# A change to a kernel

A Trainium2 kernel in raw Bass. Each change is traced through the code before it is run; then its result is given, and at the end why.

## The inputs

From the reference program:

~~~python
D_MODEL = 1024
BATCH = 1
SEQ = 512
DEPTH = 1
DEC_BATCH = 1
DEC_SEQ = 512
PAST_LEN = 128
GRID_W = 64
EPS = 1e-6
SSD_HEAD_DIM = 64
D_INNER = D_MODEL // 2
SSD_HEADS = D_INNER // SSD_HEAD_DIM
SSD_GROUPS = 2
SSD_STATE = 64
SSD_CHUNK = 128
CONV_W = 4
CONV_LEFT = (CONV_W - 1) // 2
CONV_CH = D_INNER + 2 * SSD_GROUPS * SSD_STATE
DT_MIN = 0.001
DT_MAX = 0.1
NA_HEADS = 4
NA_HEAD_DIM = D_MODEL // 16
NA_WIDTH = NA_HEADS * NA_HEAD_DIM
NA_MAX_KH = 8
NA_KW = 16
POOL_WINDOWS = (2, 4, 8, 16)
POOL_GROUPS = 4
POOL_WIDTH = D_MODEL - D_INNER - NA_WIDTH
POOL_GROUP_DIM = POOL_WIDTH // POOL_GROUPS
D_MIX = D_INNER + NA_WIDTH + POOL_WIDTH
D_IN = D_INNER + CONV_CH + 2 * SSD_HEADS + 3 * NA_WIDTH + POOL_WIDTH
SPLIT_POINTS = (D_INNER, D_INNER + CONV_CH, D_INNER + CONV_CH + 2 * SSD_HEADS, D_INNER + CONV_CH + 2 * SSD_HEADS + NA_WIDTH, D_INNER + CONV_CH + 2 * SSD_HEADS + 2 * NA_WIDTH, D_INNER + CONV_CH + 2 * SSD_HEADS + 3 * NA_WIDTH)
N_MEM = 256
~~~

The reference program's inputs, by name, type and shape:

~~~text
x_prompt: float32 [1, 512, 1024]
x_sample: float32 [1, 512, 1024]
mem_prompt: float32 [1, 256, 1024]
mem_sample: float32 [1, 256, 1024]
norm_mix: float32 [1, 1024]
w_in: float32 [1, 1024, 2320]
conv_w: float32 [1, 4, 768]
conv_b: float32 [1, 768]
dt_bias: float32 [1, 2, 8]
a_log: float32 [1, 2, 8]
d_skip: float32 [1, 8]
ssd_norm: float32 [1, 512]
na_q_norm: float32 [1, 64]
na_k_norm: float32 [1, 64]
na_rpb: float32 [1, 4, 15, 31]
pool_w: float32 [1, 4, 64, 64]
pool_scale: float32 [1, 256]
w_out: float32 [1, 1024, 1024]
norm_xa: float32 [1, 1024]
norm_mem: float32 [1, 1024]
w_xq: float32 [1, 1024, 512]
w_xkv: float32 [1, 1024, 1024]
xq_norm: float32 [1, 128]
xk_norm: float32 [1, 128]
w_xo: float32 [1, 512, 1024]
norm_ffn: float32 [1, 1024]
w_router_group: float32 [1, 1024, 4]
b_router_group: float32 [1, 4]
w_router_expert: float32 [1, 1024, 32]
b_router_expert: float32 [1, 32]
w_e_gate: float32 [1, 32, 1024, 256]
w_e_up: float32 [1, 32, 1024, 256]
w_e_down: float32 [1, 32, 256, 1024]
~~~

## The kernel

This version passes the check below. Parts that the changes do not touch are left out, as marked.

~~~python
from contextlib import ExitStack
import concourse.bass as bass
import numpy as np
from concourse import mybir
F32 = mybir.dt.float32
F32R = mybir.dt.float32r
F16 = mybir.dt.float16
BF16 = mybir.dt.bfloat16
I32 = mybir.dt.int32
U32 = mybir.dt.uint32
ALU = mybir.AluOpType
ACT = mybir.ActivationFunctionType
AX_X = mybir.AxisListType.X
P = 128
D = 1024
KT = D // P
SEQS = 2
T = 512
TPS = T // P
NT = SEQS * TPS
EPS = 1e-6
NEG = -1e30
SSD_H, SSD_P, SSD_G, SSD_N = 8, 64, 2, 64
D_INNER = SSD_H * SSD_P
CONV_W = 4
# ... lines 26 to 32 left out
NG, EPG, NE = 4, 8, 32
# ... lines 34 to 36 left out
U_QK, U_V, U_BCU, U_XS, U_Z = range(5)
# ... lines 38 to 45 left out
def timeline():
    tl = []
    def mixed(main, *others):
        for group in spread(main, *others):
            tl.extend(group)
    def spread(main, *others):
        n, out = len(main), []
        for i, step in enumerate(main):
            out.append(list(step if isinstance(step, list) else [step]))
# ... lines 55 to 58 left out
    def quarters(u):
        return [("w", u, q) for q in range(4)]
    for s in range(SEQS):
        t0 = s * TPS
        u0 = 5 * s
        tiles = range(t0, t0 + TPS)
        if s == 0:
            tl += [("norm", "mix", 0), ("w", U_QK, 0), ("norm", "mix", 1), ("w", U_QK, 1), ("hT", "mix", 0),
                   ("norm", "mix", 2), ("w", U_QK, 2), ("hT", "mix", 1), ("norm", "mix", 3), ("w", U_QK, 3),
                   ("hT", "mix", 2)]
        *heads, last = lagged("qk", tiles)
        heads = spread(heads, quarters(u0 + U_V))
        if s == 0:
            heads[0].insert(1, ("hT", "mix", 3))
            heads[0].append(("init",))
        dtv = [[("dtp", s)] + last, [("vc", s, 0)], [("dtt", s), ("vt", s, 0), ("vc", s, 1)], [("vt", s, 1)]]
        main = heads + spread(dtv, quarters(u0 + U_BCU))
        mixed(main, ssd_groups(s - 1)[:-1] if s else [])
        conv, conv_t, u, u_t, na1, na2, nav = ([(kind, s, m) for m in range(n)] for kind, n in (
            ("conv", 6), ("convT", 5), ("u", 2), ("uT", 2), ("na1", 4), ("na2", 4), ("nav", 4)))
        st, nxt = ("mix", range(t0 + TPS, t0 + 2 * TPS)) if s == 0 else ("mem", range(4))
        z, norm, h_t = [("z", "z", i) for i in tiles], [("norm", st, i) for i in nxt], [("hT", st, i) for i in nxt]
# ... lines 81 to 91 stand in the diff
    main = spread(heads, quarters(U_MV))
    mv, mix_t = [("mv", "mv", i) for i in range(4)], [("mixT", "out", i) for i in range(NT)]
    main += spread([[mv[0]] + last, [mv[1], mix_t[0]], [mv[2], mix_t[1]], [mv[3], mix_t[2]]], quarters(U_OUT0),
                   [("xld", i) for i in range(TPS)])
    main += spread([[("out", "out", i, 0)] + ([mix_t[3]] if i == 0 else []) for i in range(TPS)], quarters(U_OUT1))
    mixed(main, ssd_groups(1))
    tl += [("xld", i) for i in range(TPS, NT)]
    for i in range(TPS):
        tl += [("out", "out", i, 1), mix_t[TPS + i]]
    tl += [("out", "out", i, 0) for i in range(TPS, NT)]
# ... lines 102 to 127 stand in the diff
    for i in tiles:
        out.append([("hn1", st, i)] + ([("hn3", st, i - 1)] if i > tiles[0] else []) + [("hn2", st, i)])
    return out + [[("hn3", st, tiles[-1])]]
def ssd_groups(s):
    dec, x, y, yn, out = ([(kind, s, c) for c in range(TPS)] for kind in ("sdec", "xdt", "sy", "yn", "sout"))
# ... lines 133 to 139 stand in the diff
    if kind == "conv" or kind in ("vc", "vt", "dtp", "z", "mv", "hn1", "dt", "sback", "sout", "router", "dtt", "out", "rank", "place"):
        return 1
    if kind == "hn3":
        return 1
    if kind == "u":
# ... lines 145 to 149 left out
    if kind == "hT":
# ... lines 151 to 153 left out
    if kind == "sy":
        return 4 if step[2] < TPS - 1 else 3
    if kind == "na1" or kind == "xs1":
        return 2
    if kind == "na2":
        return 2 if step[2] < 3 else 1
    if kind == "nav":
        return 1
    if kind == "xs2":
        return 2
    if kind == "xav":
        return 1
    if kind == "xo":
        return 2
    return 0
UNIT_OF = {"qk": U_QK, "z": U_Z, "mk": U_MK, "mv": U_MV, "xq": U_XQ}
class Plan:
    def __init__(self):
        self.tl = timeline()
        self.place = {}
        self.nth = {}
        seen = {}
        for step in self.tl:
# ... lines 177 to 190 left out
        for step in self.tl:
            if step[0] == "w":
                self.raws.append(step)
            elif step[0] == "norm" and step[1] in ("mix", "mem"):
                self.raws.append(step)
            elif step[0] == "mixT":
                self.raws.append(step)
        self.loads = [x for x in self.tl if x[0] == "xld" or x in self.raws]
        at = {x: k for k, x in enumerate(self.tl)}
        def freed(x):
            return at["hT", x[1], x[2]] if x[0] == "norm" else at[x]
        self.raw_at, self.raw_before, self.last_in = {}, {}, {}
        landed = [0] * N_PLACES
        for x in self.raws:
            late = x[0] == "w" and x[1] >= U_XQ
            if x[:2] == ("norm", "mix") and x[2] < TPS:
# ... lines 207 to 213 left out
            landed[p] += 16 if x[0] == "norm" else 32
            self.raw_at[x] = p, landed[p]
        self.ht = [x for x in self.tl if (x[0] == "hT" and x[1] != "ffn") or x[0] == "mixT"]
        self.ht_no = {x: i for i, x in enumerate(self.ht)}
        self.hs = [x for x in self.tl if x[0] == "hT" or x[0] == "mixT"]
        self.hs_no = {x: i for i, x in enumerate(self.hs)}
    def own_release(self, step, j):
        kind = step[0]
        if kind == "hT" and step[1] != "ffn":
            hs = [x for x in self.tl if (x[0] == "hT" and x[1] != "ffn") or x[0] == "mixT"]
# ... lines 224 to 226 left out
        if kind == "conv":
# ... lines 228 to 230 left out
        if kind == "xo":
            return "x2", 2 * self.nth[step] + j + 1
        if kind == "hn1":
            return "hnorm", self.nth[step] + 1
        if kind == "xav":
            return "o_low", self.nth[step] + 1
        return None
    def unit_last(self, u):
        if u < 10:
            s, k = divmod(u, 5)
            t = s * TPS + TPS - 1
            return {U_QK: ("hn1", "qk", t), U_V: ("vc", s, 1), U_BCU: ("u", s, 1), U_XS: ("conv", s, 3),
                    U_Z: ("z", "z", t)}[k]
        return {U_MK: ("hn1", "mk", 3), U_MV: ("mv", "mv", 3), U_OUT0: ("out", "out", NT - 1, 0),
                U_OUT1: ("out", "out", NT - 1, 1), U_XQ: ("hn1", "xq", NT - 1), U_XO: ("xo", NT - 1)}[u]
    def ht_last(self, use):
        st, i = use[1], use[2]
        return {"mix": ("z", "z", i), "mem": ("mv", "mv", i), "out": ("out", "out", i, 1), "xa": ("hn1", "xq", i)}[st]
def encoder_layer(nc, dram, out):
    plan = Plan()
    TL = plan.tl
    ctx = ExitStack()
    with ctx:
# ... lines 254 to 298 left out
        zg = carve(D_INNER)
# ... lines 300 to 305 left out
        gain = sb("gain", [P, D])
# ... lines 307 to 321 left out
        y1 = sb("y1", [P, D_INNER])
# ... lines 323 to 362 left out
        dec = sm("dec", [P, 2, SSD_H, P])
# ... lines 364 to 379 left out
        hf = sb("hf", [P, KT, P])
# ... lines 381 to 403 left out
        decays = [dec, nc.alloc_sbuf_tensor_at("dec1", [P, 2, SSD_H, P], F32, offset=at["prob"])]
        oneh_p = nc.alloc_sbuf_tensor_at("oneh_p", [P, 2 * NT, P], BF16, offset=at["raw0"])
        idv = nc.alloc_sbuf_tensor_at("idv", [P, 2, NT, 2, NE], BF16, offset=at["y1"])
# ... lines 407 to 543 left out
        gain_ld = {st: sem(f"gain_ld_{st}") for st in ("mix", "mem", "ffn")}
# ... lines 545 to 551 left out
        z_ld = sem("z_ld")
        u_win = sem("u_win")
# ... lines 554 to 566 left out
        y_done = sem("y_done")
# ... lines 568 to 579 left out
        def pb(step, j=0):
            return bank[plan.place[step, j] % N_BANKS]
        def wait_full(eng, step, j=0):
            n = plan.place[step, j]
            eng.wait_ge(full[n % N_BANKS], n // N_BANKS + 1)
        def wait_released(eng, step, j=0):
            own = plan.own_release(step, j)
            if own:
                eng.wait_ge(named[own[0]], own[1])
            else:
                n = plan.place[step, j]
                eng.wait_ge(free[n % N_BANKS], plan.free_no[step, j])
        def take(pe, step, j=0):
# ... lines 593 to 596 left out
        def is_full(step, j=0):
            return full[plan.place[step, j] % N_BANKS]
        def is_free(step, j=0):
            return free[plan.place[step, j] % N_BANKS]
# ... lines 601 to 605 left out
        def wait_raw_used(eng, step):
            if step[0] == "w":
                eng.wait_ge(w_low, 1 + nth(*step))
            elif step[0] == "norm":
                wait_full(eng, ("hT",) + step[1:], 1)
# ... lines 611 to 619 left out
        def nth(*step):
            return plan.nth[step]
# ... lines 622 to 642 left out
        def decayed(pool, s, dr, c, per_head, heads):
            if dr:
                if (s, c) != (0, TPS - 1):
                    prev = ("sback", s, c + 1) if c < TPS - 1 else ("sy", s - 1, TPS - 2)
                    wait_full(pool, prev, 3 if prev[0] == "sy" else 0)
            else:
                prev = ("sy", s, c - 1) if c else ("sback", s, 1)
                wait_full(pool, prev, 3 if prev[0] == "sy" else 0)
# ... lines 651 to 677 left out
        def _(sp):
# ... lines 679 to 687 left out
            for step in plan.loads:
                if step[0] == "xld":
                    i = step[1]
                    if i == 0:
                        wait_released(sp, ("nav", 1, 3))
# ... lines 693 to 741 left out
                if step == ("w", U_QK, 0):
                    sp.dma_start(gain[:, :], row(dram["norm_mix"], D)).then_inc(gain_ld["mix"], 16)
# ... lines 744 to 755 left out
            def load_down(n):
                if n == 0:
                    wait_full(sp, ("xs1", NT - 1), 1)
                    wait_released(sp, ("xs1", NT - 1), 1)
                elif n == 1:
                    wait_full(sp, ("xav", NT - 1))
                elif n == 2:
                    wait_full(sp, ("router", NT - 1))
# ... lines 764 to 768 left out
            wait_full(sp, ("hn1", "xq", NT - 1))
# ... lines 770 to 792 left out
        def _(pe):
# ... lines 794 to 834 left out
            for step in TL:
# ... lines 836 to 840 left out
                if kind == "hT":
# ... lines 842 to 844 left out
                    else:
                        pe.wait_ge(xn_done, 1 + nth("norm", st, i))
# ... lines 847 to 886 left out
                elif kind == "convT" and step[2] <= 4:
                    s, m = step[1], step[2]
                    pe.wait_ge(conv_out, 1 + nth("conv", s, m))
# ... lines 890 to 897 left out
                elif kind == "uT":
                    m = step[2]
                    pe.wait_ge(u_win, 1 + nth(*step))
# ... lines 901 to 922 left out
                elif kind == "sdec":
                    s, c = step[1], step[2]
                    tok = slice(c * P, (c + 1) * P)
                    pe.wait_ge(conv_out, 1 + max(nth("conv", s, 4), nth("conv", s, 5)))
# ... lines 927 to 940 left out
                elif kind == "sy":
                    s, c = step[1], step[2]
                    tok = slice(c * P, (c + 1) * P)
                    if c:
                        wait_released(pe, ("sy", s, c - 1), 3)
                    else:
                        pe.wait_ge(sf_done, s + 1)
                    if c < TPS - 1:
                        wait_released(pe, ("sback", s, c + 1))
# ... lines 950 to 975 left out
                elif kind == "na1":
                    s, m = step[1], step[2]
                    for i in range(s * TPS, s * TPS + TPS):
                        wait_released(pe, ("hn3", "qk", i))
# ... lines 980 to 1010 left out
                elif kind == "nav":
                    s, m = step[1], step[2]
                    for half in range(2 if m < 3 else 1):
                        wait_released(pe, ("na2", s, m), half)
# ... lines 1015 to 1044 left out
                elif kind == "xs1":
                    i = step[1]
                    s = i // TPS
                    wait_released(pe, ("hn3", "xq", i))
                    if i == 0:
                        wait_released(pe, ("hn3", "mk", 3))
# ... lines 1051 to 1057 left out
                elif kind == "xs2":
# ... lines 1059 to 1066 left out
                elif kind == "xav":
                    i = step[1]
                    s = i // TPS
                    for half in range(2):
                        wait_released(pe, ("xs2", i), half)
# ... lines 1072 to 1079 left out
                elif kind == "xo":
# ... lines 1081 to 1091 left out
                elif kind == "router":
                    i = step[1]
                    for half in range(2):
                        wait_released(pe, ("hT", "ffn", i), half)
                    pe.wait_ge(router_g, 1)
                    b = take(pe, step)
                    for k in range(KT):
                        last = pe.matmul(b[:, 0:NL], hf[:, k, :], router_w[:, k, :], start=k == 0,
                                         stop=k == KT - 1)
                    last.then_inc(is_full(step), 1)
                elif kind == "rank":
# ... lines 1103 to 1203 left out
        def _(act):
# ... lines 1205 to 1212 left out
            def stored(i):
                for j in range(i, i + 4):
                    act.wait_ge(x_st[j % TPS], 16 * (j // TPS + 1))
                act.wait_ge(xn_done, 1 + nth("norm", "ffn", i + 3))
# ... lines 1217 to 1223 left out
            for step in TL:
# ... lines 1225 to 1228 left out
                elif kind == "pre":
                    gate_high(0, step[1])
                elif kind == "w":
                    u, q = step[1], step[2]
                    wait_raw(act, step)
                    if u >= 2:
                        prev = plan.unit_last(u - 2)
                        wait_full(act, prev, bank_uses(prev) - 1)
# ... lines 1237 to 1243 left out
                elif kind == "norm":
# ... lines 1245 to 1247 left out
                    if st in ("mix", "mem"):
                        if k:
                            act.wait_ge(sq_done, k)
                        if st == "mem":
                            wait_full(act, ("sy", 0, TPS - 1), 0)
                        wait_raw(act, step)
                        src, dst = raw_of(step), squares
                    else:
                        dst = normed(st, i)
                        if st == "xa" and before_it:
                            wait_full(act, before_it[-1], 1)
                        elif not (st == "ffn" and i):
                            wait_raw_used(act, plan.last_in[2 if st == "xa" else 3])
                        if st == "xa":
# ... lines 1262 to 1266 left out
                        src = x_sb[:, i, :]
                    act.activation(dst, src, ACT.Square, accum_out=ssq[:, k:k + 1]).then_inc(sq_done, 1)
                    if st == "ffn":
                        if i >= TPS:
                            act.wait_ge(x_st[i - TPS], 16)
# ... lines 1272 to 1278 stand in the diff
                        copy(hf[:, 4 * half:4 * half + 4, :], pb(step, half)[:, :].rearrange("p (a b) -> p a b", a=4))\
                            .then_inc(is_free(step, half), 1)
                elif kind in ("hT", "mixT"):
                    k = plan.ht_no[step]
# ... lines 1283 to 1288 stand in the diff
                            wait_full(act, step, half)
                            src = pb(step, half)[:, :]
                        else:
                            wait_raw(act, step)
                            src = raw_of(step)[:, half * 512:half * 512 + 512]
                        copy(hTh[:, 4 * half:4 * half + 4, c], src.rearrange("p (a b) -> p a b", a=4))\
                            .then_inc(high, 1)
                elif kind == "hn1":
# ... lines 1297 to 1302 left out
                    act.activation(sqb[:, :], pb(step)[:, :], ACT.Square).then_inc(hsq, 1)
                elif kind == "vc":
                    s, m = step[1], step[2]
                    wait_full(act, step)
                    prev = ("vt", s, 0) if m else ("hn3", "qk", s * TPS + TPS - 1)
                    wait_full(act, prev)
                    copy(qn[:, :].rearrange("p (b r c) -> p b r c", b=TPS, r=ROWS),
                         pb(step)[:, :].rearrange("p (r b c) -> p b r c", b=TPS, r=ROWS)).then_inc(is_free(step), 1)
                elif kind == "dtp":
                    wait_full(act, step)
                    if step[1]:
                        act.wait_ge(conv_out, 1 + nth("conv", step[1] - 1, 3))
                    copy(cth[0:16, :], pb(step)[0:16, :]).then_inc(is_free(step), 1)
                elif kind == "dtt":
# ... lines 1317 to 1319 left out
                    copy(dtr[:, :, :].rearrange("p c h -> p (c h)"), pb(step)[:, 0:64]).then_inc(is_free(step), 1)
                elif kind == "vt":
                    s, m = step[1], step[2]
                    wait_full(act, step)
                    if s:
                        wait_full(act, ("nav", s - 1, 3))
                    copy(v_sb[:, :, m * P:(m + 1) * P], pb(step)[:, :].rearrange("p (b d) -> p b d", b=TPS))\
                        .then_inc(is_free(step), 1)
                elif kind == "mv":
                    wait_full(act, step)
                    wait_na_pool(act)
                    copy(xv[:, step[2], :], pb(step)[:, :]).then_inc(is_free(step), 1)
                elif kind == "conv":
# ... lines 1333 to 1338 left out
                    act.activation(cacc[:, k % 2, :], pb(step)[:, :], ACT.Identity, scale=cwh[:, m, 1:2],
                                   bias=cbh[:, m:m + 1]).then_inc(conv_in, 1)
                elif kind == "act":
                    k = nth("conv", *step[1:])
# ... lines 1343 to 1346 left out
                elif kind == "convT":
                    s, m = step[1], step[2]
                    if m <= 4:
                        wait_full(act, step)
                        src = pb(step)[:, :].rearrange("p (a b) -> p a b", a=TPS)
                        if s:
                            act.wait_ge(xdt_done, TPS * s)
                            act.wait_ge(xw_done, 6 * s)
                            wait_full(act, ("sy", s - 1, TPS - 2), 3)
                            act.wait_ge(y_done, TPS * s)
                        dst = xs[:, :, m * P:(m + 1) * P] if m < 4 else btm[:, :, :]
                        copy(dst, src).then_inc(is_free(step), 1)
                elif kind == "u":
# ... lines 1360 to 1365 left out
                    copy(up[:, 8:T + 8], pb(step)[:, :]).then_inc(is_free(step), 1)
                elif kind == "z":
# ... lines 1368 to 1371 left out
                    act.wait_ge(hsum, before("hn1", step))
                    act.activation(sqb[:, :], pb(step)[:, :], ACT.Tanh, scale=0.5).then_inc(zt_done, 1)
                elif kind == "dtv":
# ... lines 1375 to 1393 left out
                elif kind == "sy":
                    k = nth(*step)
                    act.wait_ge(y_done, k + 1)
                    for g in range(SSD_G):
                        r = slice(g * 256, g * 256 + 256)
                        last = act.activation(y2[:, r], y1[:, r], ACT.Square, accum_out=yss[:, g:g + 1])
                    last.then_inc(ysq_done, 1)
                elif kind in ("na1", "xs1"):
                    k = softmaxes.index(step)
                    act.wait_ge(max_done, k + 1)
                    w = 256 if kind == "xs1" or step[2] < 3 else P
                    if kind == "xs1":
                        wait_transposed(act, k)
                        if step[1] == 0:
                            wait_full(act, ("sy", SEQS - 1, TPS - 1), 0)
                    for j in range(4):
                        src = pb(step, j // 2)[:, (j % 2) * 256:(j % 2) * 256 + 256] if kind == "xs1" else prob[:, j, 0:w]
                        ins = act.activation(prob[:, j, 0:w], src, ACT.Exp, bias=nmx[:, j:j + 1],
                                             accum_out=psm[:, j:j + 1])
                        if kind == "xs1" and j % 2:
                            ins.then_inc(is_free(step, j // 2), 1)
                    if kind == "na1":
                        ins.then_inc(exp_done, 1)
                elif kind in ("na2", "xs2"):
                    wait_full(act, step, 0)
                    copy(probT[:, 0:4, :], pb(step, 0)[:, :].rearrange("p (a b) -> p a b", a=4))\
                        .then_inc(is_free(step, 0), 1)
                elif kind == "xav":
                    wait_full(act, step)
                    if step[1]:
                        wait_full(act, ("xo", step[1] - 1), 1)
                    copy(oTh[:, :], pb(step)[:, :]).then_inc(o_high, 1)
# ... lines 1426 to 1432 left out
            def down_high(n):
# ... lines 1434 to 1436 left out
                elif n == 0:
                    wait_full(act, ("xo", NT - 1), 1)
# ... lines 1439 to 1488 left out
        def _(dve):
# ... lines 1490 to 1515 left out
            def normalise(step):
                w = 256 if step[0] == "xs1" or step[2] < 3 else P
                if step[0] == "xs1":
# ... lines 1519 to 1527 left out
            for step in TL:
# ... lines 1529 to 1531 left out
                elif kind == "pre":
# ... lines 1533 to 1543 left out
                elif kind == "norm":
                    st, i = step[1], step[2]
                    k = nth(*step)
                    if step == ("norm", "ffn", 0):
                        dve.wait_ge(router_ld, 64)
                        dve.wait_ge(r_pool, N_RPOOL)
                        tt(router_w[:, :, :], router_w[:, :, :], per_head(g_ffn, NL), ALU.mult).then_inc(router_g, 1)
                    dve.wait_ge(rs_done, k + 1)
# ... lines 1552 to 1557 stand in the diff
                    for half in range(2):
                        dve.wait_ge(high, 2 * k + half + 1)
                        src = pb(step, half)[:, :] if kind == "hT" else raw_of(step)[:, half * 512:half * 512 + 512]
                        f = slice(4 * half, 4 * half + 4)
                        tt(hTl[:, f, c], src.rearrange("p (a b) -> p a b", a=4), hTh[:, f, c].bitcast(F32),
                           ALU.subtract).then_inc(low, 1)
                elif kind == "hn1":
# ... lines 1565 to 1570 left out
                elif kind == "hn2":
                    k = nth(*step)
                    g, n = HN_GROUPS[step[1]]
                    first = ("hn1",) + step[1:]
                    dve.wait_ge(hrms, k + 1)
                    if k:
                        wait_full(dve, ("hn3",) + head_norms[k - 1][1:])
                    if before("vt", step):
                        wait_full(dve, ("vt", before("vt", step) // 2 - 1, 1))
                    tt(heads(qn[:, :], g), heads(pb(first)[:, :], g), per_head(hrs[:, k % 2, 0:g], n), ALU.mult)\
                        .then_inc(hnorm, 1)
                elif kind == "hn3":
                    st, i = step[1], step[2]
                    wait_full(dve, step)
                    b = pb(step)
                    c = slice((i % TPS) * P, (i % TPS + 1) * P)
                    if st == "qk":
# ... lines 1588 to 1596 left out
                        ts(kT[:, :, c], b[:, 256:512].rearrange("p (a t) -> p a t", a=2), g_na[:, 1:2], None,
                           ALU.mult).then_inc(is_free(step), 1)
                    elif st == "mk":
                        wait_na_pool(dve)
                        ts(xkT[:, :, c], b[:, :].rearrange("p (a t) -> p a t", a=4), g_xa[:, 1:2], None, ALU.mult)\
                            .then_inc(is_free(step), 1)
                    else:
                        ts(xqT[:, :, :], b[:, :].rearrange("p (a t) -> p a t", a=4), g_xa[:, 0:1], None, ALU.mult)\
                            .then_inc(is_free(step), 1)
                elif kind == "conv":
# ... lines 1607 to 1609 left out
                    b = pb(step)
# ... lines 1611 to 1619 left out
                elif kind == "act":
                    m, k = step[2], nth("conv", *step[1:])
# ... lines 1622 to 1624 left out
                elif kind == "z":
# ... lines 1626 to 1629 left out
                    stt(zg[:, :], sqb[:, :], 1.0, pb(step)[:, :], ALU.add, ALU.mult).then_inc(zg_done, 1)
                elif kind == "uT":
                    s, m = step[1], step[2]
                    for j in range(2):
                        r = slice(64 * j, 64 * j + 64)
                        wait_full(dve, step, j)
                        ts(wa[r, 0:T], pb(step, j)[r, :], p_scale[r, m:m + 1], None, ALU.mult)\
                            .then_inc(is_free(step, j), 1)
                elif kind == "dtv":
# ... lines 1639 to 1644 left out
                elif kind == "dtw":
# ... lines 1646 to 1652 left out
                elif kind == "dt":
                    k = nth(*step)
                    wait_full(dve, step)
                    b = pb(step)
                    link(dve.tensor_copy(cs[:, :, :, :].rearrange("p d c h -> p (d c h)"), b[:, 0:64]))
                    dve.tensor_copy(tot[:, :, :].rearrange("p c h -> p (c h)"), b[:, 64:128])\
                        .then_inc(is_free(step), 1)
# ... lines 1660 to 1668 left out
                elif kind in ("sback", "sy"):
                    s, c = step[1], step[2]
                    if kind == "sy":
# ... lines 1672 to 1675 left out
                        for g in range(SSD_G):
                            wait_full(dve, step, 1 + g)
                            b, r, hd = pb(step, 1 + g), slice(256 * g, 256 * g + 256), slice(4 * g, 4 * g + 4)
                            ins = tt(heads(y1[:, r], 4), heads(b[:, 0:256], 4), per_head(ecs[:, 0, c, hd], SSD_P),
# ... lines 1680 to 1682 left out
                                         per_head(ecs[:, 1, c, hd], SSD_P), ALU.mult)
                            ins.then_inc(is_free(step, 1 + g), 1)
                        wait_released(dve, step, 1)
                        wait_released(dve, step, 2)
                        if c < TPS - 1:
# ... lines 1688 to 1693 stand in the diff
                    new = S_f[:, :] if kind == "sy" else S_b[:, c - 1, :]
                    dr = 0 if kind == "sy" else 1
                    blocks = [(g, slice(64 * g, 64 * g + 64), slice(256 * g, 256 * g + 256)) for g in range(SSD_G)]
                    if kind == "sback" or c < TPS - 1:
                        wait_full(dve, step, j)
                        for g, r, cols in blocks if not first else ():
                            link(tt(heads(new[r, :], 4), heads(old[r, :], 4),
                                    per_head(edec[r, c, dr * 8 + 4 * g:dr * 8 + 4 * g + 4], SSD_P), ALU.mult))
                        for g, r, cols in blocks:
                            if first:
                                ins = dve.tensor_copy(new[r, :], pb(step, j)[r, cols])
                            else:
# ... lines 1706 to 1717 stand in the diff
                        r = slice(256 * g, 256 * g + 256)
                        ins = ts(y2[:, r], y1[:, r], yrs[:, g:g + 1], None, ALU.mult)
                    ins.then_inc(yn_done, 1)
                elif kind == "sdec":
                    s, c = step[1], step[2]
# ... lines 1723 to 1728 left out
                    for g in range(SSD_G):
                        wait_full(dve, step, g)
                        for dr in range(2):
                            ins = tt(cbm[:, dr, g, :], pb(step, g)[:, 0:P], tri[:, dr, :], ALU.mult)
                        ins.then_inc(is_free(step, g), 1)
                    if k > 1:
                        wait_full(dve, ("sy",) + chunks[k - 2], 0)
                    if c == 1:
                        wait_full(dve, ("nav", s, 3))
                    for dr in range(2):
                        for g in range(SSD_G):
                            j = 2 + 2 * dr + g
                            wait_full(dve, step, j)
                            tt(decays[c % 2][:, dr, 4 * g:4 * g + 4, :], pb(step, j)[:, :].rearrange("p (h l) -> p h l", h=4),
                               per_head(cs[:, dr, c, 4 * g:4 * g + 4], P), ALU.min).then_inc(is_free(step, j), 1)
# ... lines 1744 to 1751 left out
                elif kind == "sout":
# ... lines 1753 to 1755 left out
                    for j in range(4):
                        ins = ts(y1[:, j * P:(j + 1) * P], pb(step)[:, j * P:(j + 1) * P], ssd_g[:, j:j + 1], None, ALU.mult)
                    ins.then_inc(is_free(step), 1)
                elif kind == "na1":
# ... lines 1760 to 1763 left out
                    if s and m == 0:
                        wait_full(dve, ("sy", s - 1, TPS - 1), 0)
                    for par in range(2):
                        wait_full(dve, step, par)
                        for pair in range(2):
                            dst = prob[:, 2 * par + pair, 0:w]
                            src = pb(step, par)[:, pair * w:(pair + 1) * w]
# ... lines 1771 to 1776 left out
                        ins.then_inc(is_free(step, par), 1)
# ... lines 1778 to 1782 left out
                elif kind == "xs1":
                    for half in range(2):
                        wait_full(dve, step, half)
                        ins = dve.tensor_reduce(mx[:, 2 * half:2 * half + 2],
                                                pb(step, half)[:, :].rearrange("p (a c) -> p a c", a=2), AX_X, ALU.max)
                        link(ins)
                    ts(nmx[:, :], mx[:, :], -1.0, None, ALU.mult).then_inc(max_done, 1)
                elif kind == "xsn":
                    normalise(("xs1", step[1]))
                elif kind in ("na2", "xs2"):
                    n_bk = prob_banks(step)
                    if n_bk == 2:
                        wait_full(dve, step, 1)
                        dve.tensor_copy(probT[:, 4:8, :], pb(step, 1)[:, :].rearrange("p (a b) -> p a b", a=4))\
                            .then_inc(is_free(step, 1), 1)
                elif kind == "nav":
# ... lines 1799 to 1802 left out
                    b = pb(step)
                    to = nao[:, :, :].rearrange("p a (r c) -> p a r c", r=ROWS)
                    if m < 3:
                        dve.tensor_copy(to[:, :, :, 8 + 16 * m:24 + 16 * m],
                                        b[:, 0:256].rearrange("p (a r c) -> p a r c", a=2, r=ROWS))\
                            .then_inc(is_free(step), 1)
                    else:
# ... lines 1810 to 1812 left out
                        ins.then_inc(is_free(step), 1)
                elif kind == "xav":
                    dve.wait_ge(o_high, step[1] + 1)
                    tt(oTl[:, :], pb(step)[:, :], oTh[:, :].bitcast(F32), ALU.subtract).then_inc(o_low, 1)
                elif kind == "out":
# ... lines 1818 to 1821 left out
                    tt(x_sb[:, i, r], x_sb[:, i, r], pb(step)[:, :], ALU.add).then_inc(x1, 1)
                elif kind == "xo":
                    i = step[1]
                    for half in range(2):
                        wait_full(dve, step, half)
                        r = slice(512 * half, 512 * half + 512)
                        tt(x_sb[:, i, r], x_sb[:, i, r], pb(step, half)[:, :], ALU.add).then_inc(x2, 1)
                elif kind == "router":
# ... lines 1830 to 1838 left out
                    k = nth("norm", "ffn", i)
                    stt(logits[:, i, :], pb(step)[:, 0:NL], rs[:, k:k + 1], router_b[:, :], ALU.mult, ALU.add)\
                        .then_inc(is_free(step), 1)
                elif kind == "topk":
                    i = step[1]
                    wait_released(dve, ("router", i))
# ... lines 1845 to 1862 left out
                elif kind == "slots":
                    i = step[1]
                    first = ("rank", i)
                    wait_full(dve, first)
                    tt(r_both1[:, :, :], oh[:, :, i, :], pb(first)[:, 0:NE].unsqueeze(1).to_broadcast([P, 2, NE]),
                       ALU.mult).then_inc(is_free(first), 1)
# ... lines 1869 to 1873 left out
                elif kind == "place":
                    wait_full(dve, step)
                    dve.wait_ge(hn_st, 16 * NT)
                    link(dve.tensor_copy(r_id[:, :, :].rearrange("p a b -> p (a b)"), pb(step)[:, 0:2 * NE]))
# ... lines 1878 to 1880 left out
                    stt(hrow1[:, :], hrow[:, :], -1.0, hrow2[:, :], ALU.add, ALU.add).then_inc(is_free(step), 1)
# ... lines 1882 to 2038 left out
        def _(pool):
# ... lines 2040 to 2057 left out
            for step in TL:
# ... lines 2059 to 2061 left out
                elif kind == "norm":
# ... lines 2063 to 2065 left out
                elif kind == "gain":
                    name = {"mem": "norm_mem", "xa": "norm_xa", "ffn": "norm_ffn"}[step[1]]
                    pool.wait_ge(xn_done, before("norm", step))
                    if step[1] == "ffn":
                        wait_mixed(pool)
                    pool.dma_start(GAIN[step[1]][:, :], bass.AP(dram[name].tensor, 0, [[0, P], [1, D]])).then_inc(gain_ld["ffn" if step[1] == "ffn" else "mem"], 16)
                    if step[1] == "ffn":
# ... lines 2073 to 2088 left out
                elif kind == "router":
                    i = step[1]
                    pool.wait_ge(xn_done, 1 + nth("norm", "ffn", i))
                    pool.dma_start(hn_dram[i * P:(i + 1) * P, :], xn_ffn[:, :]).then_inc(hn_st, 16)
                elif kind == "hn1":
# ... lines 2094 to 2099 left out
                elif kind == "z":
                    k = nth(*step)
                    pool.wait_ge(zg_done, k + 1)
                    pool.dma_start(z_dram[k], zg[:, :]).then_inc(z_st[k % TPS], 16)
                elif kind == "u":
# ... lines 2105 to 2119 left out
                        r = slice(64 * j, 64 * j + 64)
                        pool.tensor_scalar(w[r, 16:T], w[r, 16:T], p_inv[r, m, 0:1], None, ALU.mult)
                        pool.tensor_tensor(w[r, 8:16], w[r, 8:16], p_inv[r, m, 1:9], ALU.mult)
                        link(pool.tensor_tensor(w[r, T:T + 8], w[r, T:T + 8], p_inv[r, m, 9:17], ALU.mult))
                    for j, w in enumerate((wa, wb)):
                        r = slice(64 * j, 64 * j + 64)
                        ins = pool.tensor_tensor(up[r, 8:T + 8], w[r, 8:T + 8], up[r, 8:T + 8], ALU.subtract)
                    ins.then_inc(u_win, 1)
                elif kind == "uT":
                    s, m = step[1], step[2]
                    for j in range(2):
                        wait_released(pool, step, j)
                    pool.dma_start(mix_dram[s * TPS:(s + 1) * TPS, :, 6 + m, :].rearrange("c p t -> p c t"),
                                   wa[:, 0:T].rearrange("p (c t) -> p c t", c=TPS)).then_inc(po_st[s], 16)
                elif kind == "convT" and step[2] == 3:
                    s = step[1]
# ... lines 2136 to 2139 left out
                elif kind == "sback" and step[2] > 1:
                    decayed(pool, step[1], 1, step[2] - 1, per_head, heads)
                elif kind == "xdt":
# ... lines 2143 to 2146 left out
                    if k:
                        wait_full(pool, ("sy",) + chunks[k - 1], 0)
                        pool.wait_ge(y_done, k)
# ... lines 2150 to 2153 left out
                    pool.dma_start(zg[:, :], z_dram[k]).then_inc(z_ld, 16)
                    if c < TPS - 1:
                        decayed(pool, s, 0, c, per_head, heads)
                elif kind == "sy":
# ... lines 2158 to 2162 left out
                elif kind == "sout":
                    s, c = step[1], step[2]
                    wait_released(pool, step)
                    pool.dma_start(mix_dram[s * TPS + c, :, 0:4, :], y1[:, :].rearrange("p (a b) -> p a b", a=4)).then_inc(ssd_st[s], 16)
                elif kind == "nav" and step[2] == 3:
# ... lines 2168 to 2180 left out
            def gather_rows(n):
                e = expert(n)
                if n > 2:
                    pool.wait_ge(xg_full, 2 * n - 4)
                fetch(xg[n % 3][:, :], hn_dram, idh[:, e:e + 1], last_row).then_inc(xg_ld[n % 3], 16)
# ... lines 2186 to 2202 left out
            gather_rows(0)
            gather_rows(1)
            for i in range(NT):
                pool.wait_ge(x_st[i % TPS], 16 * (i // TPS + 1))
            gather_rows(2)
# ... lines 2208 to 2218 stand in the diff
                out_rows(n)
            pool.wait_ge(out_st, 16 * 8)
            def more_first():
                for n in range(NE - 4, NE):
                    store_rows(n)
# ... lines 2224 to 2254 left out
def layouts(inputs):
# ... lines 2256 to 2258 left out
    conv = i["conv_w"].reshape(CONV_W, 6, P).transpose(2, 1, 0).reshape(P, 24)
    cols = [conv, by_p(i["conv_b"]), by_p(i["pool_scale"]), by_p(i["ssd_norm"]), twice(i["na_q_norm"]),
# ... lines 2261 to 2291 left out
~~~

## The check

Each version is built for the chip and then run in the instruction-level simulator with its race detector on. The run must end, and the outputs must be finite and agree with the reference within bounds. A version can fail by a data race, a semaphore race, a deadlock, NaN or inf, wrong values, a read of memory that it has not written, or a refusal by the build. The simulator fills memory that was never written with NaN and refuses most reads of bytes that still belong to an earlier tile. The race detector takes semaphore waits and drains, with what follows from them, as order. Queue order serves between TensorE's matmuls and transposes, except in the row-tile case below; on another engine it does not order a compute instruction's write after an earlier compute instruction's read, whatever the distance. It also counts as data races, when nothing orders them, two engines on one PSUM bank and 32-partition quadrant, reads included; two matmuls from different row tiles of one tiling mode into one bank and quadrant; and two Pool instructions in which different Q7 cores both read or both write the same 16 partitions, the cores being counted from each operand's start partition. A wait on an engine's compute instruction covers its earlier compute instructions. Most reads of SBUF or PSUM bytes last written under another tensor's name are refused, padding included.

## Change 1, to the kernel above

~~~diff
--- before.py
+++ after.py
@@ -81,11 +81,11 @@
         act = [("act", s, m) for m in range(6)]
         mixed([[u[0], na1[0]], [conv[4]], [act[4], conv[5], conv_t[4]] + (ssd_groups(s - 1)[-1] if s else []),
                [act[5], na2[0], u_t[0], u[1], nav[0]]], quarters(u0 + U_XS))
-        mixed([[na1[1], conv[0]], [act[0], conv[1], conv_t[0], na2[1]]], quarters(u0 + U_Z))
-        tl += [act[1], conv[2], conv_t[1], u_t[1], nav[1], ("dtv", s), act[2], na1[2], conv[3], norm[0], ("dtw", s), act[3],
-               norm[1]]
-        mixed([[z[0], conv_t[2], h_t[0], na2[2]], [z[1], h_t[1], norm[2], nav[2], na1[3], ("dt", s)],
-               [z[2], h_t[2], conv_t[3], norm[3], na2[3]], [("sback", s, 3), z[3], ("sback", s, 2), nav[3], h_t[3]]],
+        mixed([[conv[0]], [act[0], conv[1], conv_t[0]]], quarters(u0 + U_Z))
+        tl += [z[0], na1[1], act[1], conv_t[1], conv[2], u_t[1], na2[1], z[1], act[2], conv_t[2], norm[0], nav[1], ("dtv", s),
+               conv[3], na1[2], ("dtw", s), norm[1]]
+        mixed([[z[2], act[3], conv_t[3], h_t[0], na2[2]], [h_t[1], nav[2], norm[2], ("dt", s), na1[3]],
+               [z[3], h_t[2], norm[3], na2[3], ("sback", s, 3)], [("sback", s, 2), nav[3], h_t[3]]],
               quarters(u0 + 5 if s == 0 else U_MK))
         tl.append(("gain", "xa" if s else "mem"))
     *heads, last = lagged("mk", range(4))
@@ -102,26 +102,25 @@
     mixed([[("out", "out", TPS, 1), ("norm", "xa", 0)], [("out", "out", TPS + 1, 1), ("hT", "xa", 0), ("norm", "xa", 1)],
            ("out", "out", TPS + 2, 1)], quarters(U_XQ))
     xo = quarters(U_XO)
-    tl += [("gain", "ffn"), ("hn1", "xq", 0), ("hn2", "xq", 0), ("out", "out", TPS + 3, 1), ("hn3", "xq", 0),
-           ("hT", "xa", 1), ("norm", "xa", 2), xo[0], xo[1], ("xs1", 0), ("xsn", 0), ("hn1", "xq", 1), ("hn2", "xq", 1),
-           xo[2], xo[3]]
-    for i in range(NT):
+    tl += [("gain", "ffn"), ("hn1", "xq", 0), ("hn2", "xq", 0), ("out", "out", TPS + 3, 1), ("hT", "xa", 1),
+           ("norm", "xa", 2), ("hn3", "xq", 0), xo[0], xo[1], ("hn1", "xq", 1), ("hn2", "xq", 1), ("xs1", 0),
+           ("xsn", 0), xo[2], xo[3]]
+    for i in range(NT - 1):
         def on(j, *steps):
             return list(steps) if 0 <= j < NT else []
-        ranked = on(i - 2, ("rank", i - 2), ("slots", i - 2))
-        tl += on(i + 2, ("hT", "xa", i + 2)) + [("xs2", i)] + on(i + 1, ("hn3", "xq", i + 1))
-        if i == NT - 1:
-            tl += [("hT", "ffn", i - 1)]
-        tl += [("xav", i)] + on(i + 1, ("xs1", i + 1))
-        if i < NT - 1:
-            tl += on(i - 1, ("hT", "ffn", i - 1)) + [("xsn", i + 1)] + on(i + 2, ("hn1", "xq", i + 2), ("hn2", "xq", i + 2))
-        tl += ranked + on(i - 1, ("norm", "ffn", i - 1))
-        if i == NT - 1:
-            tl.append(("pre", 0))
-        tl += on(i - 1, ("router", i - 1), ("topk", i - 1)) + [("xo", i)] + on(i + 3, ("norm", "xa", i + 3))
+        ranked = on(i - 2, ("topk", i - 2), ("rank", i - 2), ("slots", i - 2))
+        tl += [("xs2", i)] + on(i + 2, ("hT", "xa", i + 2)) + [("hn3", "xq", i + 1), ("xav", i), ("xs1", i + 1)]
+        if i < NT - 2:
+            tl += ranked[:1] + on(i - 1, ("norm", "ffn", i - 1)) + [("xsn", i + 1), ("hn1", "xq", i + 2), ("hn2", "xq", i + 2)]
+            tl += ranked[1:] + on(i - 1, ("hT", "ffn", i - 1)) + [("xo", i)] + on(i + 3, ("norm", "xa", i + 3))
+            tl += on(i - 1, ("router", i - 1))
+        else:
+            tl += [("hT", "ffn", i - 1), ("xsn", i + 1)] + ranked[:1] + [("norm", "ffn", i - 1), ("xo", i), ("router", i - 1)]
+            tl += ranked[1:]
     i = NT - 1
-    tl += [("norm", "ffn", i), ("hT", "ffn", i), ("rank", i - 1), ("slots", i - 1), ("router", i), ("pre", 1), ("topk", i),
-           ("rank", i), ("slots", i)]
+    tl += [("xs2", i), ("hT", "ffn", i - 1), ("xav", i), ("topk", i - 2), ("norm", "ffn", i - 1), ("router", i - 1),
+           ("rank", i - 2), ("slots", i - 2), ("pre", 0), ("topk", i - 1), ("xo", i), ("rank", i - 1), ("hT", "ffn", i),
+           ("slots", i - 1), ("norm", "ffn", i), ("router", i), ("pre", 1), ("topk", i), ("rank", i), ("slots", i)]
     return tl + [("place",)]
 def lagged(st, tiles):
     out = []
@@ -133,7 +132,7 @@
     groups = [[("sback", s, 1), dec[0], x[0]], [dec[1]]]
     for c in range(TPS):
         groups.append([y[c]] + x[c + 1:c + 2])
-        groups.append(dec[c + 2:c + 3] + [yn[c], out[c]])
+        groups.append([yn[c], out[c]] + dec[c + 2:c + 3])
     return groups
 def bank_uses(step):
     kind = step[0]
@@ -1272,7 +1271,7 @@
                         act.dma_start(px_dram[i * P:(i + 1) * P, :], x_sb[:, i, :]).then_inc(x_st[i % TPS], 16)
                 elif kind == "hT" and step[1] == "ffn":
                     i = step[2]
-                    for half in range(2):
+                    for half in range(1 if i == NT - 1 else 2):
                         wait_full(act, step, half)
                         if i and half == 0:
                             wait_full(act, ("router", i - 1))
@@ -1283,6 +1282,8 @@
                     c = ht_cols(step)
                     if k >= TPS:
                         prev = plan.ht_last(plan.ht[k - TPS])
+                        if prev[0] == "z":
+                            wait_full(act, ("conv", prev[2] // TPS, 3))
                         wait_full(act, prev, bank_uses(prev) - 1)
                     for half in range(2):
                         if kind == "hT":
@@ -1552,6 +1553,11 @@
                     dve.wait_ge(gain_ld["mem" if st == "xa" else st], 32 if st == "xa" else 16)
                     src = raw_of(step) if st in ("mix", "mem") else x_sb[:, i, :]
                     stt(normed(st, i), src, rs[:, k:k + 1], GAIN[st][:, :], ALU.mult, ALU.mult).then_inc(xn_done, 1)
+                elif step == ("hT", "ffn", NT - 1):
+                    wait_full(dve, step, 1)
+                    wait_full(dve, ("router", NT - 2))
+                    dve.tensor_copy(hf[:, 4:8, :], pb(step, 1)[:, :].rearrange("p (a b) -> p a b", a=4))\
+                        .then_inc(is_free(step, 1), 1)
                 elif kind == "mixT" or kind == "hT" and step[1] != "ffn":
                     k = plan.ht_no[step]
                     c = ht_cols(step)
@@ -1688,6 +1694,11 @@
                             link(tt(y1[:, :], y1[:, :], y2[:, :], ALU.add))
                         link(tt(heads(y2[:, :], 8), heads(xs[:, c, :], 8), per_head(d_row[:, :], SSD_P), ALU.mult))
                         link(tt(y1[:, :], y1[:, :], y2[:, :], ALU.add))
+                        wait_full(dve, step, 0)
+                        tt(y1[:, :], y1[:, :], pb(step, 0)[:, :], ALU.add).then_inc(is_free(step, 0), 1)
+                        wait_released(dve, step, 0)
+                        dve.wait_ge(z_ld, 16 * (k + 1))
+                        tt(y1[:, :], y1[:, :], zg[:, :], ALU.mult).then_inc(y_done, 1)
                     j = 3 if kind == "sy" else 0
                     first = kind == "sback" and c == TPS - 1
                     old = S_f[:, :] if kind == "sy" else None if first else S_b[:, c, :]
@@ -1706,12 +1717,6 @@
                                 ins = tt(new[r, :], new[r, :], pb(step, j)[r, cols], ALU.add)
                         ins.then_inc(is_free(step, j), 1)
                         wait_released(dve, step, j)
-                    if kind == "sy":
-                        wait_full(dve, step, 0)
-                        tt(y1[:, :], y1[:, :], pb(step, 0)[:, :], ALU.add).then_inc(is_free(step, 0), 1)
-                        wait_released(dve, step, 0)
-                        dve.wait_ge(z_ld, 16 * (k + 1))
-                        tt(y1[:, :], y1[:, :], zg[:, :], ALU.mult).then_inc(y_done, 1)
                 elif kind == "yn":
                     dve.wait_ge(yrs_done, nth(*step) + 1)
                     for g in range(SSD_G):
@@ -2208,11 +2213,12 @@
             for n in range(4):
                 gather_sums(n)
             gather_rows(3)
+            gather_rows(4)
             for n in range(1, NE):
                 if 1 < n < NE - 2:
                     store_rows(n - 2)
-                if n + 3 < NE:
-                    gather_rows(n + 3)
+                if n + 4 < NE:
+                    gather_rows(n + 4)
                 if 2 < n < NE - 1:
                     gather_sums(n + 1)
             for n in range(NE - 4, NE):
~~~

### Trace

**Step 1. The hunks in order.**
- Timeline, encoder part: `z` moves among the `conv`, `act` and `convT` steps, with `conv[3]` after `z[0]`, `z[1]`. `convT[3]` moves to the first group of the last `mixed`, and `dt` stays in the second. Touches zg, sqb, cacc, hTh/hTl, xs and the PSUM places.
- Timeline, cross-attention and router part: new order of xs2, hT, hn3, xav, topk, norm ffn, xo, router, rank and pre.
- `ssd_groups`: `yn`, `sout` now come before `sdec(c+2)`.
- ACT, `hT ffn`: only half 0 for the last tile.
- ACT, `hT`/`mixT`: an extra wait on `conv(s,3)`.
- DVE: new branch copying half 1 of `("hT","ffn",7)` into hf.
- DVE, `sy`: the y1 finish and `y_done` move before the state update.
- Pool, experts: `gather_rows(4)` before the loop, then `gather_rows(n + 4)`.

**Step 2. Are all weights and hT columns still safe?**
U_Z quarters are spread with `conv[0]`, `conv[1]`, all before `z[0]`. Their slot owner is `u-2`, the BCU unit, last `("u", s, 1)`, which is earlier. The following quarters (u0+5 or MK) wait on `unit_last` of U_XS, `("conv", s, 3)`, listed before that `mixed`. `h_t[0]` overwrites tile 0's columns, read by `z[0]` and by every conv. `z[0]` no longer follows `conv[3]`, so the wait on z does not itself cover it; `wait_full(act, ("conv", prev[2] // TPS, 3))` does, for prev tiles 0..3 (s=0) and 4..7 (s=1). `z[3]` stands before `h_t[2]` and `h_t[3]`. DVE's hTl write follows ACT through `high`. Covered.

**Step 3. The reordered z with zg and sqb.**
z's Tanh goes into sqb and DVE writes zg after it. Lines 1368-1371 and 1626-1629 are left out, so their reuse waits cannot be read. Counts through `nth("z")` keep their order, because the z steps stay in sequence.

**Step 4. Does `convT[3]` before `dt` matter to any engine?**
Each engine walks TL in order. The new run is
`[z[2], act[3], convT[3], h_t[0], na2[2]]`, `[h_t[1], nav[2], norm[2], dt, na1[3]]`, `[z[3], h_t[2], norm[3], na2[3], sback3]`.
Before, the order was norm[2], then dt, then convT[3].
ACT at convT[3] copies PSUM to xs and needs only the transpose and earlier sequence counts. PE needs `conv_out`. Neither touches dt.

Pool has a branch `elif kind == "convT" and step[2] == 3:`, body left out at 2136-2139. What it does follows from the other calls of `decayed`. The branch `sback` with `step[2] > 1` calls it with dr=1 and c = 2 and 1; `xdt` calls it with dr=0. Yet `decayed` tests `(s, c) != (0, TPS - 1)` for dr=1, so a call with c=3 exists. The one remaining fitting Pool branch is convT 3: once xs is complete, Pool makes the decayed inputs of the backward state at chunk 3, consumed by `sback(s,3)`.

**Step 5. What does that call need?**
The decayed inputs scale xs by each head's decay to the chunk edge. The cumulative sums `cs` and `tot` are written only in DVE's `dt` step: `wait_full(dve, step)`, then copies of `b[:, 0:64]` and `b[:, 64:128]`. So `decayed` for sequence s must come after `dt(s)`, either by a wait or as a race. The wait itself is in unseen lines 651-677 or 2136-2139. As the earlier version passes the race detector, and Pool and DVE share no queue, something orders them there, likely such a wait: TL order alone would not order them.

**Step 6. Can DVE reach `dt(0)` while Pool sits at `convT(0,3)`?**
Between them DVE meets h_t[0], na2[2], the weight quarter `("w", 5, 0)`, h_t[1], nav[2] and `norm[2]`, which is `("norm","mix",6)` in s=0. There DVE executes `dve.wait_ge(rs_done, k + 1)`. Who increments `rs_done`? ACT's norm branch ends with `.then_inc(sq_done, 1)` and has no reciprocal root. DVE only waits. Pool has `elif kind == "norm":` with a three-line body (2063-2065), which is where the sum of squares becomes rs. The same shape recurs for `hrms` with Pool's hn1 and `yrs_done` with Pool's sy.

Pool's `norm[2]` comes after Pool's `convT[3]` in TL. The chain is:
- Pool at convT(0,3) waits on dt(0)'s results;
- DVE at norm mix 6 waits on `rs_done >= 7`, which Pool's norm mix 6 gives;
- Pool cannot get there until it leaves convT(0,3);
- DVE's dt(0) is queued behind its norm mix 6.

In the old order dt preceded convT[3], so DVE passed norm[2] with Pool free: no cycle. In s=1 the same positions recur with `("norm","mem",2)`.

**Step 7. Could norm[2] fall after dt by `spread`?**
`mixed` keeps the order inside each main group and only adds quarters. norm[2] stands before dt in group two. No escape.

**Step 8. `sy` reorder.**
y1 is summed through `link`, then takes `pb(step, 0)`, is released, waits `z_ld` and multiplies by zg. Once `y_done` is given, ACT squares y1 into y2, while the state update touches only S_f or S_b, edec and bank j=3. Pool's next xdt waits on `sy` bank 0 full and `y_done`; its `decayed` waits separately on `wait_full(pool, prev, 3)`, so the state matmul's input is not overwritten early. PE waits `wait_released(pe, ("sy", s, c - 1), 3)`. convT of the next sequence also waits on bank 3 of chunk 2. Nothing is lost from y_done coming sooner.

**Step 9. `ssd_groups`.**
For c=0 the order is sy0, xdt1, yn0, sout0, sdec2. sdec2's DVE wait is on sy0 bank 0, already issued. sout writes y1 after yn's PE read chain is full. In order on all engines.

**Step 10. Router part.**
In the loop i=0..6, hT ffn covers 0..5 and the tail 6, 7; norm ffn and router likewise; topk and rank 0..4 then 5, 6, 7; xo 0..6 then 7; norm xa 3..7. Each occurs once. hf half 1 of tile 7 is written by DVE after `wait_full(dve, ("router", NT - 2))`, and router 6 is earlier in TL. PE waits `wait_released` on both halves. ACT's half 0 uses another bank place, and DVE reading PSUM into SBUF is legal.

**Step 11. Gathers.**
`gather_rows(4)` waits `xg_full >= 4` and writes slot 1. In the loop n=1 takes row 5 (wait 6), n=2 row 6 after `store_rows(0)` (wait 8), n=27 row 31 (wait 58). Rows 0..31 each occur once. Whether the expert pipeline can reach those counts without a later store lies in unseen lines.

**Step 12. Weighing.**
The strongest finding is the Pool/DVE cycle of steps 4 to 6, met in the first sequence on every schedule, before any expert code. It depends on inferring two hidden bodies: Pool's convT 3 reading dt results, and Pool's norm giving rs_done. Both are well pinned by the printed callers and waiters. Without such a wait the same move would instead let Pool read `dt` results not yet written. The forecast is a deadlock.

Verdict before the run: it deadlocks (chance of passing: 24 in 100).

### Result

The version deadlocked.

~~~text
DeadlockException: Deadlock detected!
simulate(): machine quiescent with 16 timeline(s) still parked — deadlock:
  Core 0: DVE waits for PL, PL waits for DVE.
  The program has branches, so an instruction said to be still to come may never run.
  Core 0: DVE is stuck at I-8468 (EventSemaphore, just before kernel.py:1555): rs_done (Sem194) is 6 and must be >= 7. PL I-11008 (TensorTensor, kernel.py:2052) would add 1, but comes 4 instructions after I-11002, where PL is stuck; 21 more instructions would add to it.
  Core 0: PL is stuck at I-11002 (EventSemaphore, just before kernel.py:650): dt_v (Sem233) is 2 and must be >= 4. DVE I-8477 (TensorTensor, kernel.py:1669) would add 1, but comes 6 instructions after I-8468, where DVE is stuck; 5 more instructions would add to it.
  Core 0: SP is stuck at I-208 (DMACopy, kernel.py:722): w_low (Sem192) is 21 an
~~~

## Trying a fix

Step 6 found this cycle. DVE I-8468 has `rs_done` 6 of 7, at norm mix 6; Pool I-11002 has `dt_v` 2 of 4, just before line 650 in `decayed`. The message is cut within SP's entry. `conv_t[3]` must follow `dt`, behind `norm[2]`; both sequences share that line.

~~~diff
--- before.py
+++ after.py
@@ -85,5 +85,5 @@
         tl += [z[0], na1[1], act[1], conv_t[1], conv[2], u_t[1], na2[1], z[1], act[2], conv_t[2], norm[0], nav[1], ("dtv", s),
                conv[3], na1[2], ("dtw", s), norm[1]]
-        mixed([[z[2], act[3], conv_t[3], h_t[0], na2[2]], [h_t[1], nav[2], norm[2], ("dt", s), na1[3]],
+        mixed([[z[2], act[3], h_t[0], na2[2]], [h_t[1], nav[2], norm[2], ("dt", s), conv_t[3], na1[3]],
                [z[3], h_t[2], norm[3], na2[3], ("sback", s, 3)], [("sback", s, 2), nav[3], h_t[3]]],
               quarters(u0 + 5 if s == 0 else U_MK))
~~~

Pool now gives norm mix 6 its `rs_done` before it stops for `dt`, so DVE passes and reaches `dt`; `conv_t[3]` still precedes `sback(s, 3)`. PSUM places are recomputed from the timeline. What remains are faults the deadlock may have hidden: the scratch reuse of `z` among the `act` steps, whose waits are left out, and the earlier `gather_rows(n + 4)`. The printed waits of the other moves hold, which favours a pass. Chance of passing: 69 in 100.

The patched version passed the check.

The passing run confirms that placing `conv_t[3]` after `dt` cures the cycle, and shows no second fault in the other hunks; it was not run on a chip. The patch gives up `conv_t[3]` ahead of `h_t[0]`, yet keeps it ahead of `h_t[2]`. "`conv_t[3]` must follow `dt`" is too strict: by the known waits, `dt` ahead of `norm[2]` also breaks the cycle. Whether the `dt_v` wait itself lies "in `decayed`" rests on left-out lines.

## Why change 1 failed

The deciding rule is in the code and the message: each engine walks TL in order, so a wait blocks every later step on that engine. Before the change, DVE and Pool both met `norm[2]` and `dt` ahead of `conv_t[3]`, so Pool had served `norm[2]` before it stopped for `dt`. A chip would hang too: the Trainium skill's debugging page gives unsatisfiable semaphore waits as a cause of hangs (not run).

The trace in hindsight. The forecast was right. Steps 4 to 6 decided it. They rested on left-out bodies; the message confirms by name a Pool wait on a count that DVE gives and Pool's increment of `rs_done`, and the patched version bears the order out.

Two details are false. Step 6 says the ACT branch "ends with `.then_inc(sq_done, 1)`"; an `if st == "ffn":` block with a wait and a DMA follows. Step 8 says the update touches "only S_f or S_b, edec and bank j=3"; `sback`, which writes `S_b`, uses `j = 3 if kind == "sy" else 0`, so bank 0.

Step 11's waits 4, 6, 8 and 58 recount correctly. Step 3's zg reuse and step 11's expert pipeline, both left open, pass the check in the patched version, though the lines that order them stay unseen.

To carry over. When a step moves in a timeline that several engines walk in order, list for each engine the waits it meets between the old and new places, and check that these waits close no cycle, over two engines or more, in which each engine waits on a later step of the next.
